# A change to a kernel

A Trainium2 kernel in raw Bass. Each change is traced through the code before it is run; then its result is given, and at the end why.

## The inputs

From the reference program:

~~~python
D_MODEL = 1024
BATCH = 1
SEQ = 128
DEPTH = 2
DEC_BATCH = 1
DEC_SEQ = 512
PAST_LEN = 128
GRID_W = 64
HY_W = 256
HY_ORDER = 2
N_BANDS = 8
POS_EMB = 1 + 2 * N_BANDS
FILT_HID = 64
N_HEADS = 8
Q_LORA = 256
KV_LORA = 128
NOPE_DIM = 64
ROPE_DIM = 32
V_DIM = 64
ROPE_BASE = 10000.0
Q_BLOCK = 128
FN_GROUPS = 4
FN_GROUP_W = 64
FN_W = FN_GROUPS * FN_GROUP_W
N_BRANCH = 3
D_FF = 2816
EPS = 1e-6
IN_COLS = 3 * HY_W + Q_LORA + KV_LORA + ROPE_DIM + FN_W + N_BRANCH * D_MODEL
kernel_name = 'hybrid_hyena_mla_fnet_diffusion_step'
_drawn_inputs = setup_inputs
def setup_inputs(seed: int = 0) -> dict:
    key = jax.random.key(seed)
    ks = jax.random.split(key, 32)
    f32 = jnp.float32
    def nrm(k, shape, scale=1.0):
        return jax.random.normal(k, shape, f32) * scale
    D = D_MODEL
    return {
        'x_prompt': nrm(ks[0], (BATCH, SEQ, D)),
        'x_sample': nrm(ks[1], (DEC_BATCH, DEC_SEQ, D)),
        'cache_ckv': nrm(ks[2], (DEC_BATCH, DEPTH, PAST_LEN, KV_LORA)),
        'cache_krope': nrm(ks[3], (DEC_BATCH, DEPTH, PAST_LEN, ROPE_DIM)),
        'c': nrm(ks[4], (DEC_BATCH, D)),
        'c_ctx': nrm(ks[5], (D,)),
        'w_ada': nrm(ks[6], (DEPTH, D, 9 * D), 0.5 * D ** -0.5),
        'b_ada': nrm(ks[7], (DEPTH, 9 * D), 0.01),
        'norm_g': 1.0 + nrm(ks[8], (DEPTH, 3, D), 0.05),
        'w_ffn_up': nrm(ks[9], (DEPTH, 2, D, 2 * D_FF), D ** -0.5),
        'w_ffn_down': nrm(ks[10], (DEPTH, 2, D_FF, D), D_FF ** -0.5),
        'w_in': nrm(ks[11], (DEPTH, D, IN_COLS), D ** -0.5),
        'hy_conv_w': nrm(ks[12], (DEPTH, 3, 3 * HY_W), 3 ** -0.5),
        'hy_conv_b': nrm(ks[13], (DEPTH, 3 * HY_W), 0.01),
        'hy_filt_w1': nrm(ks[14], (DEPTH, POS_EMB, FILT_HID), POS_EMB ** -0.5),
        'hy_filt_b1': nrm(ks[15], (DEPTH, FILT_HID), 0.1),
        'hy_filt_w2': nrm(ks[16], (DEPTH, FILT_HID, FILT_HID), FILT_HID ** -0.5),
        'hy_filt_b2': nrm(ks[17], (DEPTH, FILT_HID), 0.1),
        'hy_filt_w3': nrm(ks[18], (DEPTH, FILT_HID, 2 * HY_ORDER * HY_W), FILT_HID ** -0.5),
        'hy_skip': nrm(ks[19], (DEPTH, HY_ORDER, HY_W), 0.5),
        'w_hy_out': nrm(ks[20], (DEPTH, HY_W, D), HY_W ** -0.5),
        'q_norm_g': 1.0 + nrm(ks[21], (DEPTH, Q_LORA), 0.05),
        'w_qb': nrm(ks[22], (DEPTH, Q_LORA, N_HEADS * (NOPE_DIM + ROPE_DIM)), Q_LORA ** -0.5),
        'kv_norm_g': 1.0 + nrm(ks[23], (DEPTH, KV_LORA), 0.05),
        'w_kvb': nrm(ks[24], (DEPTH, KV_LORA, N_HEADS * (NOPE_DIM + V_DIM)), KV_LORA ** -0.5),
        'w_mla_o': nrm(ks[25], (DEPTH, N_HEADS * V_DIM, D), (N_HEADS * V_DIM) ** -0.5),
        'w_fnet': nrm(ks[26], (DEPTH, FN_W, D), FN_W ** -0.5),
        'w_out': nrm(ks[27], (DEPTH, D, D), D ** -0.5),
        'final_g': 1.0 + nrm(ks[28], (D,), 0.05),
    }
def setup_inputs(seed=0):
    import zlib
    import numpy as np
    out = dict(_drawn_inputs(seed))
    spreads = {}
    factors = {'cache_ckv': 8.0,
     'cache_krope': 8.0,
     'b_ada': 3.813,
     'hy_conv_b': 23.735,
     'hy_filt_b1': 6.957,
     'hy_filt_b2': 5.897,
     'q_norm_g': 8.0}
    for name, (base, spread) in spreads.items():
        noise = np.random.default_rng([zlib.crc32(name.encode()), seed]).standard_normal(out[name].shape)
        drawn = base * np.exp(spread * noise) if base else spread * noise
        out[name] = __import__('jax').numpy.asarray(drawn.astype(out[name].dtype))
    for name, factor in factors.items():
        out[name] = (out[name] * factor).astype(out[name].dtype)
    return out
~~~

## The kernel

This version passes the check below. Parts that the changes do not touch are left out, as marked.

~~~python
import math
from contextlib import ExitStack
from itertools import accumulate
import numpy as np
import concourse.bass as bass
import concourse.mybir as mybir
F32 = mybir.dt.float32
F32R = mybir.dt.float32r
ALU = mybir.AluOpType
ACT = mybir.ActivationFunctionType
AX = mybir.AxisListType
P = 128
D = 1024
KT = D // P
# ... lines 15 to 22 left out
HEADS = 8
NOPE, ROPE, VD = 64, 32, 64
# ... lines 25 to 58 left out
LAYER_KINDS = FFN_KINDS + ["mix"] * 6 + ["kept"] * 10 + (["heads"] + ["gate"] * 3) * 4 + ["proj"] * 4 + ["out"] * 4 + FFN_KINDS
# ... lines 60 to 65 left out
TABLE_OF = {KINDS.index("kept", LAYER_AT[l]) + i: t for l in range(DEPTH) for i, t in enumerate(TABLE_ORDER)}
PREPARE_OF = dict(zip([p for p, kind in enumerate(KINDS) if kind == "prepare"], PREPARED.values()))
PROJ_AT = [KINDS.index("proj", LAYER_AT[l]) for l in range(DEPTH)]
ROUNDED = list(accumulate(kind != "kept" for kind in KINDS))
# ... lines 70 to 76 stand in the diff
ADA_STEP = with_tables(ADA_LAYER, 0) + ADA_LAYER
def walk(n, first=False, last=False):
    steps = [(i, j) for i in range(n) for j in range(2)]
    if first:
# ... lines 81 to 84 left out
def turn_of(n, first=False):
    return [(i, 1 if first and i in (1, 2) else 0) for i in range(n)]
def head_order():
# ... lines 88 to 103 left out
    done, first, fills, out, busy = {}, {}, 0, [], []
    for at, (what, n) in enumerate(order):
        if what == "F":
            panel = fills // 8 // 3 * 4 + 1 + fills // 8 % 3
            first.setdefault(panel, at)
            done[panel] = at
            fills += 1
        elif what == "Q" and n % 2 == 0:
            first[n // 2 * 4] = at
        elif what == "V":
            done[n * 4] = at
        elif what == "P":
            busy.append((order.index(("T", 5 * n + 3)), at))
    rounds, splits, last = {}, {}, 0
    for panel in range(2, 18):
        last = max(last, done.get(panel - 3, -2) + ROUND_LAG)
# ... lines 120 to 122 left out
        assert last + 3 < first.get(panel, len(order) + 9)
        rounds.setdefault(min(last, len(order) - 1), []).append(panel)
# ... lines 125 to 128 left out
        assert split < first.get(panel, len(order) + 9)
        splits.setdefault(min(split, len(order) - 1), []).append(panel)
    fills = 0
    for at, (what, n) in enumerate(order):
        out.append((what, fills if what == "F" else n))
        fills += what == "F"
        out += [("R", panel) for panel in rounds.get(at, [])] + [("L", panel) for panel in splits.get(at, [])]
    assert fills == 2 * 2 * 24
    return out
# ... lines 138 to 148 stand in the diff
FILTERS += [step for f in range(5) for step in (("forward", 0, f), ("channels", f))] + [("low_sums",)]
TURNS = [("turn", 0), ("channels", 0), ("channels", 1), ("forward", 0, 0), ("channels", 2), ("forward", 0, 1)]
# ... lines 151 to 157 left out
    def __call__(self, sem, k=1):
# ... lines 159 to 162 left out
def program(nc, x, w_ada, w_up, w_down, w_mix, w_qkv, w_gate, w_proj, w_out, tables, small, cst_in, cvec, feats, par,
            w_first, c_cols, y_out, ckv_out, krope_out):
    ctx = ExitStack()
    with ctx:
        def sem(name):
            return ctx.enter_context(nc.semaphore(name))
        base = (nc.sbuf_base + 63) // 64 * 64
        def place(at, *specs):
            out = []
            for name, shape, dt in specs:
                out.append(nc.alloc_sbuf_tensor_at(name, shape, dt, offset=at))
                at += 4 * int(np.prod(shape[1:]))
                at = (at + 31) // 32 * 32
            return out, at
        (h, raw, whi), at = place(base, ("h", [P, KT, T], F32), ("raw", [P, SLOTS, PANEL], F32), ("whi", [P, SLOTS, PANEL], F32R))
        (wlo,), _ = place(base + 4 * KT * T, ("wlo", [P, SLOTS, PANEL], F32R))
        SM0 = at
        (smh, sml, cs_t, pr, ada, gm), at = place(
# ... lines 181 to 189 left out
        N0 = at
        (nh, nl), at = place(N0, ("n_hi", [P, KT, T], F32R), ("n_lo", [P, KT, T], F32R))
        W0 = at
# ... lines 193 to 199 stand in the diff
        (fqp,), _ = place(X0 + 4 * (16 * P + 20 * HYW + NSM), ("freq_pairs", [P, 2, 2, 2 * HYW], F32))
        (mz0, mz20, mk0, mr0), _ = place(
            W0, ("start_sin_h", [P, T], F32), ("start_sin_z", [P, T], F32), ("start_sin_k", [P, T], F32), ("start_sin_r", [P, T], F32))
        ada_rows = pieces[0:2, 0, :]
        (asd0, fqo), _ = place(W0, ("start_taps_abs", [P, 2, 2 * HYW], F32), ("freq_out", [P, 2, 2 * HYW], F32))
        (hid20, ab0), _ = place(base + 4 * KT * T + 4 * (2 * SLOTS - 1) * PANEL,
                                ("start_filter_hidden", [P, T], F32), ("start_abs_taps0", [P, 5, HYW], F32))
        (ft0,), _ = place(base + 4 * KT * T + 4 * (2 * SLOTS - 1) * PANEL + 4 * T, ("start_features", [P, T], F32))
        (qa, kvr, krr), A0 = place(W0, ("q_low", [P, 2, T], F32), ("kv_low", [P, T], F32), ("k_rope_h2", [P, T], F32))
        (qnh, qnl), _ = place(W0, ("qn_hi", [P, 2, T], F32R), ("qn_lo", [P, 2, T], F32R))
# ... lines 210 to 213 left out
        (hid2,), _ = place(H0, ("filter_hidden", [P, T], F32))
# ... lines 215 to 218 left out
        (fnh,), _ = place(X0, ("fnet_in_hi", [P, 2, T], F32R))
        (fah, fal), _ = place(N0, ("fnet_mid_hi", [P, 5, 512], F32R), ("fnet_mid_lo", [P, 5, 512], F32R))
        (fnl,), _ = place(XL, ("fnet_in_lo", [P, 2, T], F32R))
        (mz, mz2), _ = place(X0 + 6 * XT, ("sin_h", [P, T], F32), ("sin_z", [P, T], F32))
        (mk, mr), _ = place(XL + 6 * XT, ("sin_k", [P, T], F32), ("sin_r", [P, T], F32))
        (ab,), _ = place(X0 + 6 * XT, ("abs_taps", [P, 5, HYW], F32))
        (sd,), _ = place(XL + 6 * XT, ("taps", [P, 2, 2 * HYW], F32))
        (asd,), _ = place(X0 + 2 * XT, ("taps_abs", [P, 2, 2 * HYW], F32))
        (fh0, fl0), _ = place(base, ("filter0_hi", [P, 5, 2 * HYW], F32R), ("filter0_lo", [P, 5, 2 * HYW], F32R))
        (fh1, fl1, fq0, fq1), _ = place(
            N0, ("filter1_hi", [P, 5, 2 * HYW], F32R), ("filter1_lo", [P, 5, 2 * HYW], F32R),
            ("filter0_freq", [P, 5, 2 * HYW], F32), ("filter1_freq", [P, 5, 2 * HYW], F32))
        fhs, fls, fqs = (fh0, fh1), (fl0, fl1), (fq0, fq1)
        (uh, ul, art), _ = place(base, ("u_hi", [P, 5, HYW], F32R), ("u_lo", [P, 5, HYW], F32R), ("att_scaled", [P, 3, T], F32))
        (yh,), _ = place(X0 + 2 * XT, ("spec_hi", [P, 10, HYW], F32R))
        (yl,), _ = place(XL + 2 * XT, ("spec_lo", [P, 10, HYW], F32R))
        (asq_q,), _ = place(X0 + 6 * XT, ("att_sq_q", [P, 2, T], F32))
        (asq_kv,), _ = place(XL + 6 * XT, ("att_sq_kv", [P, T], F32))
        (krt0,), _ = place(XL, ("k_rope_tmp", [P, TL], F32))
        (pth, ptl), _ = place(base, ("probs_t_hi", [P, 5, TL], F32R), ("probs_t_lo", [P, 5, TL], F32R))
        (vh, vl, krt), _ = place(SM0, ("v_hi", [P, KEYS], F32R), ("v_lo", [P, KEYS], F32R), ("q_rope_tmp", [P, TL], F32))
# ... lines 240 to 242 left out
        (qh,), _ = place(X0 + 6 * XT, ("q_hi", [P, 2, T], F32R))
        (ql,), _ = place(XL + 6 * XT, ("q_lo", [P, 2, T], F32R))
        gate_out, _ = place(CS0, ("gate_out0", [P, T], F32), ("gate_out1", [P, T], F32))
        (pch, pcl), _ = place(PR0 + 4000, ("ctx_probs_hi", [P, TC], F32R), ("ctx_probs_lo", [P, TC], F32R))
        khs, kls = (kh, kh1), (kl, kl1)
        assert max(end1, end2, end3, end4) <= nc.sbuf_usable_end
        (gb, yc, prod), _ = place(W0, ("gates", [P, 3, 3, T], F32), ("mixed", [P, 2, T], F32), ("branch", [P, T], F32))
        tps = ctx.enter_context(nc.psum_tensor("tile_psum", [P, 2, 2, 512], F32))
        mps = ctx.enter_context(nc.psum_tensor("misc_psum", [P, 2, 2, 512], F32))
# ... lines 252 to 264 left out
        ccs = lrs
        junk = tn[:, :, :].rearrange("p a t -> p (a t)")[:, 0:D]
        def probs(n):
            return prm("w3", 0, T) if n % 3 == 2 else pm[:, n % 3, :]
        def smat(ap, at, n=P):
# ... lines 270 to 276 stand in the diff
        tile_done = [sem(f"tile_done{s}") for s in range(2)]
        tile_free = [sem(f"tile_free{s}") for s in range(2)]
        misc_done = [sem(f"misc_done{s}") for s in range(2)]
        misc_free = [sem(f"misc_free{s}") for s in range(2)]
        dve_own = sem("dve_own")
# ... lines 282 to 291 left out
        back = [sem(f"n_back{half}") for half in range(2)]
# ... lines 293 to 331 left out
            def tile(self):
                s, self.tiles = self.tiles % 2, self.tiles + 1
                return Slot(s, tile_done[s], tile_free[s], self.due)
# ... lines 335 to 339 left out
        def _(pe):
# ... lines 341 to 358 left out
            def panel():
# ... lines 360 to 370 left out
            def tile():
                return taken(slots.tile()).s
# ... lines 373 to 384 left out
            def gemm(p, b0, hi, lo, k0, n, each=None, low=False):
# ... lines 386 to 397 left out
                ins.then_inc(t.done, 1)
# ... lines 399 to 412 left out
            def pair(i, j, n, hi, lo, each=None, mid=None):
# ... lines 414 to 431 left out
                ins.then_inc(t.done, 1)
# ... lines 433 to 440 left out
            def spread(j):
# ... lines 442 to 446 left out
                ins.then_inc(m.done, 1)
# ... lines 448 to 457 left out
            def end(steps, n, hi, lo):
                for i, j in steps[-6:]:
                    early = (i, j) == (1, 1)
# ... lines 461 to 492 left out
            def mlp(n, features, hidden):
                if n == 0:
                    pe.wait_ge(feat_in, due(feat_in, 16))
                    pe.wait_ge(par_in, due(par_in, 16))
                    filter_mlp(prm("w1"), features, 17)
                else:
                    pe.wait_ge(sin_out, due(sin_out))
                    filter_mlp(prm("w2"), hidden, FHID, P)
                    due(sin_out)
            def raw_taps(o, t, hidden):
                if (o, t) == (0, 0):
                    pe.wait_ge(hid_on, due(hid_on))
                m = misc()
                pe.matmul(mps[:, m, 0, :], hidden[:, t * P:(t + 1) * P], prm("w3", o * 512, (o + 1) * 512), start=True, stop=True)\
                    .then_inc(misc_done[m], 1)
            def l1_norms(ab):
                pe.wait_ge(abs_ready, due(abs_ready, 5))
                m = misc()
                for c in range(2):
                    for g, ts in enumerate((range(4), range(4, 5))):
                        at_ = 2 * (2 * c + g)
                        for t in ts:
                            ins = pe.matmul(mps[:, m, 0, at_:at_ + 2], ab[:, t, c * P:(c + 1) * P], ones[:, 0:2],
                                            start=t == ts[0], stop=t == ts[-1])
                ins.then_inc(misc_done[m], 1)
            def first_filter(o, f):
# ... lines 519 to 524 left out
                for odd in range(2 if f < 4 else 1):
                    for part, sm in enumerate((SM_C, SM_S)):
# ... lines 527 to 530 left out
                                ins = pe.matmul(out, tb0[:, part, t, f * P:(f + 1) * P], sd0[:, o, t, a:a + HYW],
                                                start=t == 2 * odd, stop=t == 2 * odd + 1)
                        else:
# ... lines 534 to 553 stand in the diff
            def first_sums():
                token_sums(0)
# ... lines 556 to 562 stand in the diff
            spread(0)
            spread(1)
            for l in range(DEPTH):
                ffn(l == 0)
                begin(walk(6, first=True), from_norm(), False, KT, nh, nl)
                def taps(o, t):
                    raw_taps(o, t, hid2)
                def norms(o):
                    l1_norms(ab)
                for i in range(3, 6):
                    p = panel_hi()
                    gemm(p, 0, nh, nl, 0, KT, None, True)
                    if l and i < 5:
                        mlp(i - 3, ft, mz)
                    elif l:
                        taps(0, 2)
                        taps(0, 3)
                    gemm(p, KT, nh, nl, 0, KT)
                    if l and i == 4:
                        taps(0, 0)
                        taps(0, 1)
                if l:
                    taps(0, 4)
# ... lines 586 to 606 left out
                def to_channels_lo(p, part, ts, w_of):
                    panel_lo(p)
                    for c in range(2):
# ... lines 610 to 612 left out
                        if part == 1:
                            ins.then_inc(ts[c].done, 1)
# ... lines 615 to 618 left out
                def channels(t):
# ... lines 620 to 624 left out
                    ins.then_inc(m.done, 1)
# ... lines 626 to 641 left out
                def to_freq(o, f, m, ps, hi, lo, cols):
# ... lines 643 to 656 left out
                    ins.then_inc(m.done, 1)
                def filter_(o, f):
# ... lines 659 to 675 left out
                    ins.then_inc(m.done, 1)
                def combine(o, f):
# ... lines 678 to 696 left out
                def low_sums():
# ... lines 698 to 704 left out
                    ins.then_inc(m.done, 1)
# ... lines 706 to 723 left out
                keys, vals, turned = [None] * HEADS, None, None
# ... lines 725 to 742 left out
                for what, n in HEAD_ORDER:
                    h_, qt = n // 5, n % 5
                    s = panel0 + n // 2 * 4
                    if what == "Q":
# ... lines 747 to 753 left out
                        ins.then_inc(t.done, 1)
                    elif what == "K":
                        keys[n] = m = taken(slots.misc())
                        ks = [slice(0, KEYS // 2), slice(KEYS // 2, KEYS)]
                        mm3([mps[:, m.s, j, 0:KEYS // 2] for j in range(2)], blk(s, 4 + n % 2),
                            [(ckh[:, j], ckl[:, j]) for j in ks], True, True).then_inc(m.done, 1)
                    elif what == "V":
# ... lines 761 to 766 left out
                        ins.then_inc(m.done, 1)
# ... lines 768 to 781 left out
                    elif what == "T":
                        turned = t = taken(slots.head_tile())
# ... lines 784 to 786 left out
                        ins.then_inc(t.done, 1)
                    elif what == "P":
# ... lines 789 to 795 left out
                        mm3([tps[:, t.s, 1, 0:TC]], (vh[:, TL:T], vl[:, TL:T]), [(pch[:, :], pcl[:, :])], True, True)\
                            .then_inc(t.done, 1)
# ... lines 798 to 817 left out
        def _(sp):
            due = Due()
            at, tiles_in = [0], [0]
            def ada_load(n):
                for _ in range(n):
                    t = tiles_in[0]
                    if t == DEPTH * ADA_TILES:
                        return
                    tiles_in[0] += 1
                    if t < ADA_DOTS:
                        if t >= 4:
                            sp.wait_ge(ada_used, t - 3)
                        sp.dma_start(early[:, t % 4, :], w_ada[t]).then_inc(early_in[t % 4], 16)
                    elif t < ADA_EARLY:
                        pass
                    else:
                        sp.wait_ge(ada_used, t - 1)
                        sp.dma_start(adaw[:, t % 2, :], w_ada[t]).then_inc(ada_in[t % 2], 16)
            def load(src):
# ... lines 837 to 839 left out
                if p >= SLOTS and KINDS[p - SLOTS] == "prepare":
                    sp.wait_ge(table_kept[PREPARE_OF[p - SLOTS]], 32)
                elif p >= SLOTS:
                    sp.wait_ge(*freed[p - SLOTS])
                if KINDS[p] == "kept":
                    sp.wait_ge(table_kept[TABLE_OF[p]], 32)
                    sp.dma_start(whi[:, s, :].bitcast(F32), t_keep[TABLE_OF[p], 0]).then_inc(loaded[s], 16)
                    sp.dma_start(wlo[:, s, :].bitcast(F32), t_keep[TABLE_OF[p], 1]).then_inc(low_loaded[s], 16)
                else:
                    sp.dma_start(raw[:, s, 0:cols], src).then_inc(loaded[s], 16)
                if p == 1:
                    ada_load(ADA_EARLY - 4)
                if p >= 2:
                    ada_load(ADA_STEP[p - 2])
                if KINDS[p + 1:p + 2] == ["prepare"]:
                    load(tables[PREPARE_OF[p + 1]])
            def ffn(l, f):
                at_up = (l * 2 + f) * HT
                for c, n in enumerate(CHUNKS):
                    for i in range(n):
                        load(w_up[at_up + i])
                        if f == 1 and c == 0 and i == 0:
                            sp.wait_ge(c_kept, 16)
                            sp.wait_ge(y_done, KT * (l + 1))
                            sp.dma_start(cb[:, :, :], c_keep).then_inc(c_back, 16)
                    at_up += n
                    wd = w_down[0] if n == 8 else w_down[1]
# ... lines 867 to 877 stand in the diff
                    load(w_mix[l * 6 + i])
                for t in TABLE_ORDER:
# ... lines 880 to 889 left out
            for j in range(2):
                for k in range(KT):
                    sp.wait_ge(y_ready, j * KT + k + 1)
                    sp.dma_start(y_out[:, k, j * TH:(j + 1) * TH], h[:, k, j * TH:(j + 1) * TH]).then_inc(stored, 16)
            sp.wait_ge(stored, 2 * 16 * KT + DEPTH * 16)
            sp.wait_ge(krope_stored, DEPTH * 16)
# ... lines 896 to 938 left out
        def _(act):
# ... lines 940 to 942 left out
            def round_panel():
                p = at[0]
                at[0] += 1
                if p < len(KINDS) and KINDS[p] != "kept":
                    r, cols = p % SLOTS, WIDTH.get(KINDS[p], PANEL)
                    act.wait_ge(loaded[r], 16 * (p // SLOTS + 1))
                    act.activation(whi[:, r, 0:cols], raw[:, r, 0:cols], ACT.Copy).then_inc(hi_ready, 1)
# ... lines 950 to 955 left out
            def seen(slot):
                act.wait_ge(slot.done, slot.done_at)
                return slot
            def tile():
                return seen(slots.tile())
# ... lines 961 to 968 left out
            def root(out, width, m, ready):
                act.activation(halves(out), mps[:, m.s, :, 0:TH], ACT.Sqrt, bias=eps, scale=1.0 / width).then_inc(ready, 1)
            hi_made = [0]
            def token_root(j):
# ... lines 973 to 975 left out
                act.activation(rs[:, 3 * j:3 * j + 3], mps[:, m, 0, 0:6:2], ACT.Sqrt, bias=eps, scale=1.0 / D).then_inc(rms_out, 1)
# ... lines 977 to 1018 left out
            def ffn(norm, last):
                for c, n in enumerate(CHUNKS):
                    for i, j in walk(n, first=c == 0):
# ... lines 1022 to 1025 left out
                        act.activation(xh[:, i, tok], hf[:, i % 2, tok], ACT.Copy).then_inc(hid_hi, 1)
                        if (i, j) in turn_of(n, first=c == 0):
                            round_panel()
# ... lines 1029 to 1037 left out
            def split_hi(out, src, ready=op_hi):
                act.activation(out, src, ACT.Copy).then_inc(ready, 1)
# ... lines 1040 to 1044 left out
            def first_taps(o, t):
                slots.misc()
                act.wait_ge(taps_ready, due(taps_ready))
                act.activation(asd0[:, (5 * o + t) % 2, :], sd0[:, o, t, :], ACT.Abs).then_inc(abs_on, 1)
# ... lines 1049 to 1057 stand in the diff
                    if o:
                        act.wait_ge(fq_kept[f], 32)
                    act.activation(fqp[:, f, 1, :], tps[:, m.s, 1, :], ACT.Copy).then_inc(odd_out, 1)
                    first_slots[o, f] = m
                    return
                act.activation(fqo[:, o, :], tps[:, m.s, 0, :], ACT.Copy).then_inc(m.free, 1)
# ... lines 1064 to 1079 stand in the diff
                else:
                    act.wait_ge(x_in, due(x_in, 16))
                square(m)
            W3 = PAR["w3"][0]
            act.dma_start(ft0[0:17, :], feats[0:17, :]).then_inc(feat_in, 16)
            act.dma_start(ccs[:, :], c_cols).then_inc(cols_in, 16)
# ... lines 1086 to 1094 left out
            act.activation(ccs[:, :], ccs[:, :], ACT.Silu).then_inc(cols_on, 1)
# ... lines 1096 to 1098 left out
            act.dma_start(c_keep, cb[:, :, :]).then_inc(c_kept, 16)
            sin(0, hid20, mz0, mr0)
# ... lines 1101 to 1113 stand in the diff
            for b in range(4):
                act.wait_ge(fq_kept[b], 64 if b < 2 else 16)
            for l in range(DEPTH):
# ... lines 1117 to 1121 left out
                def hyena_in(j):
                    t = tile()
                    for c in range(2):
                        for bank, c0, c1, t0, t1, g in SEGMENTS[1:] if j else SEGMENTS[:1]:
                            ins = act.activation(upad[:, c, t0 + 1 + 2 * g:t1 + 1 + 2 * g], tps[:, t.s, c, c0:c1], ACT.Copy)
                            ins.then_inc(t.free if c and g == j else conv_in, 1)
                def q_in(j):
                    t = tile()
                    for c in range(2):
                        ins = act.activation(qa[:, c, j * TH:(j + 1) * TH], tps[:, t.s, c, 0:TH], ACT.Copy)
                    ins.then_inc(t.free, 1)
                norm_slot = []
                def taps(o, t):
# ... lines 1135 to 1138 left out
                def norms(o):
# ... lines 1140 to 1184 left out
                act.activation(halves(kvr[:, :]), tile2(t), ACT.Copy).then_inc(t.free, 1)
# ... lines 1186 to 1192 left out
                act.activation(halves(krr[FHID:P, :]), tps[FHID:P, t.s, :, 0:TH], ACT.Copy).then_inc(t.free, 1)
# ... lines 1194 to 1202 left out
                def filter_(o, f):
                    m = tile()
                    if f == 4:
                        act.activation(fqs[o][:, f, :], tps[:, m.s, 0, :], ACT.Copy).then_inc(m.free, 1)
                    else:
                        act.activation(fqs[o][:, f + 2, :], tps[:, m.s, 1, :], ACT.Copy).then_inc(odd_out, 1)
                def combine(o, f):
# ... lines 1210 to 1287 left out
                def gate_job(q):
# ... lines 1289 to 1291 left out
                    act.activation(gate_out[q // 2 % 2][:, q % 2 * TH:(q % 2 + 1) * TH], tps[:, 1, q % 2, 0:TH], ACT.Copy).then_inc(fill_free, 1)
                for what, n in HEAD_ORDER:
                    h_, qt = n // 5, n % 5
                    if what == "Q":
# ... lines 1296 to 1298 left out
                        act.activation(qf[R, TL:T], tps[R, t.s, 1, TL - TH:TH], ACT.Copy).then_inc(q_copy, 1)
# ... lines 1300 to 1324 left out
                    elif what == "P":
                        t = seen(slots.head_tile())
                        rows = slice((n % 2) * VD, (n % 2 + 1) * VD)
# ... lines 1328 to 1351 left out
        def _(dve):
            due = Due()
            slots = Slots(due)
            at, tiles_done, made = [0], [0], [0]
# ... lines 1356 to 1372 left out
            def seen(slot):
                dve.wait_ge(slot.done, slot.done_at)
                return slot
            def tile():
                return seen(slots.tile())
# ... lines 1378 to 1385 left out
            def add_square():
                dve.wait_ge(sq_out, due(sq_out))
                dve.tensor_tensor(acc[:, :], acc[:, :], sq[:, :], ALU.add).then_inc(sq_used, 1)
                dve.wait_ge(sq_used, due(sq_used))
# ... lines 1390 to 1396 left out
            def normalise(layer, i, j, m, ks):
# ... lines 1398 to 1411 left out
                for k in ks:
                    if k != ks[-1]:
                        coming.append(scale(k + 1))
                    t, made = coming.pop(0)
                    dve.wait_ge(t_ready, made)
# ... lines 1417 to 1431 left out
            def ada_tiles(n):
                for _ in range(n):
                    t = tiles_done[0]
                    if t == DEPTH * ADA_TILES:
                        return
                    tiles_done[0] += 1
                    if t < ADA_EARLY:
                        w, arrived = early[:, t % 4, :], early_in[t % 4]
# ... lines 1440 to 1442 left out
                    if t:
                        dve.wait_ge(ada_half, t if t < ADA_EARLY else t - (ADA_EARLY - ADA_DOTS))
                    dve.scalar_tensor_tensor(out=junk, in0=w, scalar=1.0, in1=cb[:, 0, :], op0=ALU.mult, op1=ALU.mult,
                                             accum_out=ada[:, t, 0:1]).then_inc(ada_half, 1)
                    dve.scalar_tensor_tensor(out=w, in0=w, scalar=1.0, in1=cb[:, 1, :], op0=ALU.mult, op1=ALU.mult,
                                             accum_out=ada[:, t, 1:2]).then_inc(ada_used, 1)
            def section(layer, j):
                sec = slice(layer * ADA_TILES + 8 * j, layer * ADA_TILES + 8 * j + 8)
                b_ada = cst("b_ada")[:, sec].unsqueeze(2).broadcast_to([P, 8, 2])
                dve.wait_ge(ada_used, sec.stop)
                own(dve.tensor_tensor(ada[:, sec, :], ada[:, sec, :], b_ada, ALU.add))
                if j % 3 == 1:
                    i = 8 * (j // 3)
                    ng = cst("norm_g")[:, layer * 24 + i:layer * 24 + i + 8].unsqueeze(2).broadcast_to([P, 8, 2])
                    own(dve.scalar_tensor_tensor(out=gm[:, i:i + 8, :], in0=ada[:, sec, :], scalar=1.0, in1=ng,
                                                 op0=ALU.add, op1=ALU.mult))
                elif j in (2, 8):
                    own(dve.tensor_scalar(ada[:, sec, :], ada[:, sec, :], 0.5, None, ALU.mult))
            def ada_step(n):
                for _ in range(n):
# ... lines 1463 to 1471 stand in the diff
                dve.wait_ge(sq_out, due(sq_out, 2))
                if i == 0:
# ... lines 1474 to 1481 left out
            def update(section, i, j):
                t = tile()
                for m in range(2):
                    for a, b, g in HALVES[j]:
                        hs = h[:, 2 * i + m, a:b]
                        ins = dve.scalar_tensor_tensor(out=hs, in0=tps[:, t.s, m, a - j * TH:b - j * TH],
                                                       scalar=ada[:, l * ADA_TILES + 8 * section + 2 * i + m, g:g + 1],
# ... lines 1489 to 1491 left out
            def into_h(section, plan):
                for i, j in walk(4):
                    update(section, i, j)
                    if j == 0:
                        split_panel()
                        ada_step(plan[i])
                    catch_up(j)
            def into_h_last(section, plan, layer, norm):
# ... lines 1500 to 1513 left out
                m0 = open_norm(0)
# ... lines 1515 to 1530 left out
            def ffn(f, norm, m1, last):
                plan = ADA_PLAN[f]
                for c, n in enumerate(CHUNKS):
# ... lines 1534 to 1550 left out
                    if c == 2:
                        m1 = into_h_last(2 if f == 0 else 8, plan[n:], *last)
# ... lines 1553 to 1559 left out
            def mlp(n, z, k_, r):
                m, bias = misc(), prm(("b1", "b2")[n])
                magic, c1 = 1.5 * 2 ** 23, 6.28125
                F = slice(0, P if n else FHID)
                dve.tensor_scalar(halves(z[F, :]), mps[F, m.s, :, 0:TH], bias[F, :], None, ALU.add).then_inc(m.free, 1)
                dve.wait_ge(m.free, m.free_at)
                own(dve.tensor_scalar(k_[F, :], z[F, :], 1 / (2 * math.pi), magic, ALU.mult, ALU.add))
                own(dve.tensor_scalar(k_[F, :], k_[F, :], magic, None, ALU.subtract))
                own(dve.scalar_tensor_tensor(out=r[F, :], in0=k_[F, :], scalar=-c1, in1=z[F, :], op0=ALU.mult, op1=ALU.add))
                own(dve.scalar_tensor_tensor(out=r[F, :], in0=k_[F, :], scalar=-(2 * math.pi - c1), in1=r[F, :],
                                             op0=ALU.mult, op1=ALU.add))
                dve.tensor_scalar(r[F, :], r[F, :], 3.1415925, -3.1415925, ALU.min, ALU.max).then_inc(sin_in, 1)
# ... lines 1572 to 1581 left out
            def made_taps(out, t, m):
                dve.tensor_tensor(out.rearrange("p (a c) -> p a c", a=2), mps[:, m.s, 0, :].rearrange("p (a c) -> p a c", a=2),
# ... lines 1584 to 1590 left out
            def first_taps(o, t):
                made_taps(sd0[:, o, t, :], t, misc())
                for i in ([t - 1] if t else []) + ([t] if t == 4 else []):
                    both = asd0[:, (5 * o + i) % 2, :]
                    dve.wait_ge(abs_on, due(abs_on))
# ... lines 1596 to 1603 stand in the diff
                dve.tensor_scalar(iv, mps[:, m.s, 0, 0:8:2], EPS, None, ALU.add).then_inc(m.free, 1)
                dve.wait_ge(m.free, m.free_at)
# ... lines 1606 to 1610 left out
            mlp(0, mz20, mk0, mr0)
            dve.wait_ge(w3_in, 16)
            turn_signs()
            dve.wait_ge(silu_out, due(silu_out))
# ... lines 1615 to 1625 stand in the diff
            def first_filter(o, f):
                first_slots[o, f] = slots.tile()
            def both_halves(m, low, high):
                dve.wait_ge(odd_out, due(odd_out))
                own(dve.tensor_tensor(low, tps[:, m.s, 0, :], high, ALU.add))
# ... lines 1631 to 1640 stand in the diff
            opened = []
            def first_sums():
# ... lines 1643 to 1649 stand in the diff
            normalise(0, 0, 0, m0, range(KT))
            split_panel()
            for l in range(DEPTH):
                m1 = ffn(0, (l, 0), m1, (l, 1))
# ... lines 1654 to 1664 left out
                normalise(l, 1, 1, m1, range(4))
                t10 = slots.tile()
                normalise(l, 1, 1, m1, range(4, KT))
# ... lines 1668 to 1719 left out
                def taps(o, t):
# ... lines 1721 to 1731 left out
                def combine(o, f):
# ... lines 1733 to 1805 left out
                def low_spread():
                    for rows, k0, g in (((kvr[:, :],), 2, "kv_g"), ((qa[:, 0, :], qa[:, 1, :]), 0, "q_g")):
                        m = misc()
                        for i, src in enumerate(rows):
                            dve.scalar_tensor_tensor(out=art[:, k0 + i, :], in0=src, scalar=prm(g, i, i + 1),
                                                     in1=flat(mps, m.s)[:, 0:T], op0=ALU.mult, op1=ALU.mult).then_inc(low_ready, 1)
# ... lines 1812 to 1841 left out
                for what, n in HEAD_ORDER:
# ... lines 1843 to 1887 left out
                    elif what == "P":
                        t = seen(slots.head_tile())
                        rows = slice((n % 2) * VD, (n % 2 + 1) * VD)
# ... lines 1891 to 1910 left out
                m1 = into_h_last(5, [0] * 4, l, 2)
                m1 = ffn(1, (l, 2), m1, (l + 1, 0))
            finish(1, m1)
def transform_tables():
# ... lines 1915 to 1920 left out
    def panel(m):
# ... lines 1922 to 1963 left out
def blocks(w):
    k, m = w.shape
    return w.reshape(k // P, P, m // P, P).transpose(0, 2, 1, 3)
def as_panel(bs):
    return np.concatenate(bs, axis=1)
def feature_major(a):
    return np.ascontiguousarray(a.T.reshape(-1, P, a.shape[0]).transpose(1, 0, 2))
# ... lines 1971 to 1977 stand in the diff
    down, at = [], 0
    for n in CHUNKS:
        d = inp["w_ffn_down"][:, :, at * P:(at + n) * P].reshape(DEPTH, 2, n, P, 4, 2, P)
        down.append(d.transpose(0, 1, 4, 3, 5, 2, 6).reshape(DEPTH, 2, 4, P, 2 * n * P))
        at += n
    w_down8 = np.stack(down[:2], axis=2).reshape(DEPTH * 2 * 8, P, PANEL)
    w_down6 = down[2].reshape(DEPTH * 2 * 4, P, 2 * 6 * P)
    w_mix, w_qkv, w_gate, w_proj, w_out, par = [], [], [], [], [], []
    for l in range(DEPTH):
        w = inp["w_in"][l]
        zero = np.zeros((D, NOPE), f)
# ... lines 1989 to 1992 left out
        qb, kvb = inp["w_qb"][l].reshape(2, P, HEADS, QK), inp["w_kvb"][l].reshape(P, HEADS, NOPE + VD)
# ... lines 1994 to 2000 left out
        ys = [blocks(inp[n][l]) for n in ("w_hy_out", "w_mla_o", "w_fnet")]
# ... lines 2002 to 2006 left out
        wo = blocks(inp["w_out"][l])
# ... lines 2008 to 2055 left out
~~~

## The check

Each version is built for the chip and then run in the instruction-level simulator with its race detector on. The run must end, and the outputs must be finite and agree with the reference within bounds. A version can fail by a data race, a semaphore race, a deadlock, NaN or inf, wrong values, a read of memory that it has not written, or a refusal by the build. The simulator fills memory that was never written with NaN and refuses most reads of bytes that still belong to an earlier tile.

## Change 1, to the kernel above

~~~diff
--- before.py
+++ after.py
@@ -70,7 +70,7 @@
 LOW_ARRIVED = [16 * sum(KINDS[q] == "kept" for q in range(p % SLOTS, p + 1, SLOTS)) for p in range(len(KINDS))]
 WIDTH = {"heads": 7 * P, "down6": 12 * P}
 ADA_EARLY = 16
-ADA_DOTS = 12
+ADA_DOTS = 8
 ADA_PLAN = [[0, 0, 2, 2, 1, 1, 1, 1] + [1] * 4 + [2] * 8 + [2, 2, 1, 1] + [2] * 6 + [1, 1, 0, 0],
             [0, 0, 2, 2, 1, 1, 1, 1] + [0] * 4 + [1] * 8 + [0] * 4 + [1] * 6 + [1, 1, 0, 0]]
 ADA_LAYER = ADA_PLAN[0] + [0] * (len(LAYER_KINDS) - 2 * len(FFN_KINDS)) + ADA_PLAN[1]
@@ -138,11 +138,12 @@
 ROUND_LAG = 5
 HEAD_ORDER = head_order()
 PROJECTIONS = [(1, 2, 4), (2, 6, 2), (0, 0, 2)]
-FIRST_ORDER = [("taps", 0, t) for t in range(5)] + [("taps", 1, 0), ("turned",), ("taps", 1, 1)]
-FIRST_ORDER += [("filter", 0, 0), ("taps", 1, 2), ("filter", 0, 1), ("combine", 0, 0), ("taps", 1, 3), ("filter", 0, 4)]
-FIRST_ORDER += [("combine", 0, 1), ("taps", 1, 4), ("filter", 1, 0), ("norms", 0), ("norms", 1), ("add_squares", 0, 2), ("ada",)]
-FIRST_ORDER += [("combine", 1, 0), ("add_squares", 2, 4), ("filter", 1, 1), ("ada",), ("add_squares", 4, 6), ("combine", 1, 1), ("ada",)]
-FIRST_ORDER += [("add_squares", 6, 8), ("sums",), ("filter", 1, 4)]
+FIRST_ORDER = [("taps", 0, 0), ("rows", 1), ("taps", 0, 1), ("ada",), ("taps", 0, 2), ("rows", 2), ("taps", 0, 3), ("ada",), ("taps", 0, 4)]
+FIRST_ORDER += [("rows", 3), ("taps", 1, 0), ("rows_out",), ("taps", 1, 1), ("filter", 0, 0), ("turned",), ("taps", 1, 2), ("ada",)]
+FIRST_ORDER += [("filter", 0, 1), ("combine", 0, 0), ("taps", 1, 3), ("filter", 0, 4), ("combine", 0, 1), ("taps", 1, 4), ("kept", 0, 0)]
+FIRST_ORDER += [("filter", 1, 0), ("kept", 0, 1), ("add_square", 0), ("ada",), ("add_square", 1), ("norms", 0), ("norms", 1), ("combine", 1, 0)]
+FIRST_ORDER += [("filter", 1, 1), ("add_square", 2), ("ada",), ("add_square", 3), ("kept", 1, 0), ("combine", 1, 1), ("add_square", 4), ("panel",)]
+FIRST_ORDER += [("add_square", 5), ("ada",), ("add_square", 6), ("add_square", 7), ("sums",), ("kept", 1, 1), ("filter", 1, 4)]
 FILTERS = [("filter", 0, 0), ("norms", 0), ("taps", 1, 0), ("taps", 1, 1), ("combine", 0, 0), ("filter", 0, 1), ("taps", 1, 2)]
 FILTERS += [("taps", 1, 3), ("combine", 0, 1), ("filter", 0, 4), ("taps", 1, 4), ("turn", 0), ("filter", 1, 0), ("norms", 1), ("squares",)]
 FILTERS += [("combine", 1, 0), ("filter", 1, 1), ("combine", 1, 1), ("filter", 1, 4)]
@@ -193,7 +194,7 @@
         (sg, hf, acc, sq, tn, cb, adaw), end1 = place(
             W0, ("gate_act", [P, 2, T], F32), ("hidden", [P, 2, T], F32), ("sq_sum", [P, T], F32),
             ("squares", [P, T], F32), ("scaled", [P, 2, T], F32), ("c_rows", [P, 2, D], F32), ("w_ada", [P, 2, D], F32))
-        (early, pieces), _ = place(N0, ("w_ada_early", [P, 4, D], F32), ("w_ada_rows", [P, KT, 4 * P], F32))
+        (early, pieces), _ = place(N0, ("w_ada_early", [P, 4, D], F32), ("w_ada_rows", [P, 4, 8 * P], F32))
         (ab1,), _ = place(N0 + 4 * 8 * D, ("start_abs_taps1", [P, 5, HYW], F32))
         (tb0, sd0, smraw), _ = place(
             X0, ("start_tables", [P, 2, 4, 2 * P], F32), ("start_taps", [P, 2, 5, 2 * HYW], F32), ("small_raw", [P, NSM], F32))
@@ -270,7 +271,8 @@
             return ap[:, at:at + n]
         loaded, low_loaded = [sem(f"panel_loaded{s}") for s in range(SLOTS)], [sem(f"panel_low_loaded{s}") for s in range(SLOTS)]
         hi_ready, lo_ready = sem("panel_hi_ready"), sem("panel_lo_ready")
-        early_in, piece_in = [sem(f"ada_early_in{k}") for k in range(4)], [sem(f"ada_rows_in{k}") for k in range(2)]
+        early_in, piece_in = [sem(f"ada_early_in{k}") for k in range(4)], [sem(f"ada_rows_in{k}") for k in range(4)]
+        rows_used = sem("ada_rows_used")
         cols_in, cols_on, turned_out, w3_in = sem("c_cols_in"), sem("c_cols_silu"), sem("ada_turned"), sem("w3_in")
         ada_in, ada_used = [sem(f"ada_in{k}") for k in range(2)], sem("ada_used")
         ada_half = sem("ada_half_done")
@@ -534,20 +536,24 @@
                             ins = pe.matmul(out, smraw[:, sm:sm + P], sd0[:, o, 4, a:a + HYW], start=True, stop=True)
                 ins.then_inc(m.done, 1)
             mlp(0, ft0, mz0)
+            mlp(1, ft0, mz0)
             rows = taken(slots.tile())
             pe.wait_ge(cols_on, 1)
-            def row_products(half):
-                pe.wait_ge(piece_in[half], 16)
-                for k in range(4 * half, 4 * half + 4):
-                    ins = pe.matmul(tps[0:2, rows.s, 0, :], ccs[:, 2 * k:2 * k + 2], pieces[:, k, :], start=k == 0, stop=k == KT - 1)
-                return ins
+            def row_products(i):
+                pe.wait_ge(piece_in[i], 16)
+                for k in (2 * i, 2 * i + 1):
+                    for bank in range(2):
+                        ins = pe.matmul(tps[0:2, rows.s, bank, :], ccs[:, 2 * k:2 * k + 2], pieces[:, k % 4, bank * 512:(bank + 1) * 512],
+                                        start=k == 0, stop=k == KT - 1)
+                if i == 3:
+                    ins.then_inc(rows.done, 1)
+                else:
+                    ins.then_inc(rows_used, 1)
             row_products(0)
-            mlp(1, ft0, mz0)
-            row_products(1).then_inc(rows.done, 1)
             def turn_rows():
                 pe.wait_ge(rows.free, rows.free_at)
                 m = misc()
-                for i in range(4):
+                for i in range(8):
                     ins = pe.matmul(mps[:, m, 0, 2 * i:2 * i + 2], ada_rows[:, i * P:(i + 1) * P], ident[0:2, 0:2], start=True, stop=True)
                 ins.then_inc(misc_done[m], 1)
             pe.wait_ge(consts_in, due(consts_in, 16))
@@ -556,7 +562,8 @@
                 token_sums(1)
             def nothing(*which):
                 pass
-            first = {"combine": nothing, "add_squares": nothing, "ada": nothing, "taps": lambda o, t: raw_taps(o, t, hid20), "norms": lambda o: l1_norms((ab0, ab1)[o]),
+            first = {"combine": nothing, "add_square": nothing, "ada": nothing, "kept": nothing, "rows_out": nothing, "panel": nothing,
+                     "rows": row_products, "taps": lambda o, t: raw_taps(o, t, hid20), "norms": lambda o: l1_norms((ab0, ab1)[o]),
                      "filter": first_filter, "sums": first_sums, "turned": turn_rows}
             for what, *which in FIRST_ORDER:
                 first[what](*which)
@@ -867,11 +874,14 @@
                     row = (l * 2 + f) * 8 + 4 * c if n == 8 else (l * 2 + f) * 4
                     for i in range(4):
                         load(wd[row + i])
-            for half in range(2):
-                sp.dma_start(pieces[:, 4 * half:4 * half + 4, :], w_first[4 * half:4 * half + 4].rearrange("k p c -> p k c"))\
-                    .then_inc(piece_in[half], 16)
-                ada_load(1)
-            ada_load(2)
+            for i in range(4):
+                if i > 1:
+                    sp.wait_ge(rows_used, i - 1)
+                sp.dma_start(pieces[:, 2 * i % 4:2 * i % 4 + 2, :], w_first[2 * i:2 * i + 2].rearrange("k p c -> p k c"))\
+                    .then_inc(piece_in[i], 16)
+                if i < 2:
+                    ada_load(1 + i)
+            ada_load(1)
             for l in range(DEPTH):
                 ffn(l, 0)
                 for i in range(6):
@@ -1049,9 +1059,6 @@
                 if (o, t) == (1, 0):
                     act.wait_ge(small_in, due(small_in, 16))
                     split_hi(smh[:, :], smraw[:, :], small_hi)
-                elif (o, t) == (1, 4):
-                    round_panel()
-                    round_panel()
             def first_filter(o, f):
                 m = tile()
                 if f < 4:
@@ -1064,16 +1071,18 @@
                 act.wait_ge(m.free, m.free_at)
                 act.dma_start(fq_keep[o, f], fqo[:, o, :]).then_inc(fq_kept[2 + o], 16)
             first_slots = {}
-            def first_combine(o, f):
+            def first_kept(o, f):
                 m = first_slots[o, f]
                 act.wait_ge(m.free, m.free_at)
                 for half in range(2):
                     act.dma_start(fq_keep[o, f + 2 * half], fqp[:, f, half, :]).then_inc(fq_kept[f], 16)
-            def add_squares(m0, m1):
-                for m in range(m0, m1):
-                    next_square(m)
-                if m1 == KT:
+            def one_square(m):
+                next_square(m)
+                if m == KT - 1:
                     due(sq_used)
+            def first_panel():
+                round_panel()
+                round_panel()
             def next_square(m):
                 if m:
                     act.wait_ge(sq_used, due(sq_used))
@@ -1101,13 +1110,15 @@
             sin(1, hid20, mz0, mr0)
             def first_turned():
                 slots.misc()
-            t = tile()
-            act.activation(ada_rows[:, :], tps[0:2, t.s, 0, :], ACT.Copy).then_inc(t.free, 1)
+            def rows_out():
+                t = tile()
+                act.activation(ada_rows.rearrange("p (b c) -> p b c", b=2), tps[0:2, t.s, :, :], ACT.Copy).then_inc(t.free, 1)
             def first_sums():
                 token_root(0)
                 token_root(1)
             first = {"taps": first_taps, "norms": lambda o: slots.misc(), "filter": first_filter, "sums": first_sums,
-                     "turned": first_turned, "combine": first_combine, "add_squares": add_squares, "ada": lambda: None}
+                     "turned": first_turned, "combine": lambda o, f: None, "kept": first_kept, "add_square": one_square, "ada": lambda: None,
+                     "rows": lambda i: None, "rows_out": rows_out, "panel": first_panel}
             for what, *which in FIRST_ORDER:
                 first[what](*which)
             norm_hi(0, 0, 0, range(KT))
@@ -1463,9 +1474,10 @@
                     ada_tiles(1)
                     if tiles_done[0] == ADA_DOTS:
                         tiles_done[0] = ADA_EARLY
+                        dve.wait_ge(ada_used, ADA_DOTS)
                         dve.sem_inc(ada_used, ADA_EARLY - ADA_DOTS)
-                    if tiles_done[0] % 8 == 0 and tiles_done[0] > made[0]:
-                        made[0] = tiles_done[0]
+                    while made[0] + 8 <= tiles_done[0]:
+                        made[0] += 8
                         section((made[0] - 1) // ADA_TILES, (made[0] - 1) % ADA_TILES // 8)
             def sum_squares(i, j):
                 tok = slice(j * TH, (j + 1) * TH)
@@ -1596,8 +1608,6 @@
                     dve.tensor_tensor((ab0, ab1)[o][:, i, :], both[:, 0:HYW], both[:, HYW:], ALU.max).then_inc(abs_ready, 1)
                 if (o, t) == (1, 0):
                     small_lo()
-                elif o or t % 2:
-                    ada_step(1)
             def norms(o):
                 m = misc()
                 iv = inv[:, 4 * o:4 * o + 4]
@@ -1615,11 +1625,10 @@
             ada_step(1)
             mlp(1, mz20, mk0, mr0)
             filter_hidden(hid20)
-            ada_step(1)
             slots.tile()
             def first_turned():
                 m = misc()
-                dve.tensor_copy(ada[:, ADA_DOTS:ADA_EARLY, :].rearrange("p t g -> p (t g)"), mps[:, m.s, 0, 0:8]).then_inc(m.free, 1)
+                dve.tensor_copy(ada[:, ADA_DOTS:ADA_EARLY, :].rearrange("p t g -> p (t g)"), mps[:, m.s, 0, 0:2 * (ADA_EARLY - ADA_DOTS)]).then_inc(m.free, 1)
                 dve.wait_ge(m.free, m.free_at)
             dve.wait_ge(consts_in, due(consts_in, 16))
             first_slots = {}
@@ -1631,10 +1640,9 @@
                 dve.tensor_tensor(high, tps[:, m.s, 0, :], high, ALU.subtract).then_inc(m.free, 1)
             def first_combine(o, f):
                 both_halves(first_slots[o, f], fqp[:, f, 0, :], fqp[:, f, 1, :])
-            def add_squares(m0, m1):
-                for m in range(m0, m1):
-                    add_square()
-                if m1 == KT:
+            def one_square(m):
+                add_square()
+                if m == KT - 1:
                     dve.sem_inc(sum_ready, 1)
                     dve.sem_inc(sum_ready, 1)
                     split_panel()
@@ -1643,7 +1651,8 @@
                 opened.extend([open_norm(0), open_norm(1)])
                 ada_step(1)
             first = {"taps": first_taps, "norms": norms, "filter": first_filter, "sums": first_sums, "turned": first_turned,
-                     "combine": first_combine, "add_squares": add_squares, "ada": lambda: ada_step(1)}
+                     "combine": first_combine, "kept": lambda o, f: None, "add_square": one_square, "ada": lambda: ada_step(1),
+                     "rows": lambda i: None, "rows_out": lambda: None, "panel": lambda: None}
             for what, *which in FIRST_ORDER:
                 first[what](*which)
             m0, m1 = opened
@@ -1971,7 +1980,7 @@
 def lay_out(inp):
     f = np.float32
     swap = np.concatenate([np.arange(8, 16), np.arange(8), np.arange(24, 32), np.arange(16, 24)])
-    w_first = inp["w_ada"][0][:, ADA_DOTS * P:ADA_EARLY * P].reshape(KT, P, 4 * P)
+    w_first = inp["w_ada"][0][:, ADA_DOTS * P:ADA_EARLY * P].reshape(KT, P, 8 * P)
     w_ada = inp["w_ada"].reshape(DEPTH, D, ADA_TILES, P).transpose(0, 2, 3, 1).reshape(DEPTH * ADA_TILES, P, D)
     up = inp["w_ffn_up"].reshape(DEPTH, 2, KT, P, 2, HT, P)
     w_up = up.transpose(0, 1, 5, 3, 4, 2, 6).reshape(DEPTH * 2 * HT, P, PANEL)
~~~

### Trace

1. Hunks in order.
   - `ADA_DOTS` goes from 12 to 8.
   - `FIRST_ORDER` is rewritten with `rows`, `rows_out`, `kept`, `add_square` and `panel`.
   - `pieces` becomes [P, 4, 1024].
   - `piece_in` has four semaphores; `rows_used` is new.
   - PE: `row_products(i)` uses two banks, `mlp(1)` comes first, and `turn_rows` makes eight products.
   - SP: four piece loads reuse two pairs of slots.
   - ACT: panel rounding moves to `panel`, the kept DMAs to `first_kept`, the row copy to `rows_out`.
   - DVE: `ada_step` waits before its `sem_inc` and loops over sections; `first_turned` copies 16 values.
   - Host: `w_first` is 1024 columns wide.

2. Space and host layout. `pieces` had 8\*512 = 4096 floats and now has 4\*1024 = 4096, so it still spans N0+16384 to N0+32768. `ab1` starts at N0+4\*8\*1024 = N0+32768. Columns 8\*128 to 16\*128 of layer 0 are 1024 wide, which matches `reshape(KT, P, 8 * P)`. Each DMA moves [128, 2, 1024] on both sides.

3. Can a piece overwrite data that PE still reads? `2 * i % 4` gives 0, 2, 0, 2.
   - i=2 waits `rows_used` >= 1, raised by the last matmul of `row_products(0)`, which read slots 0 and 1.
   - i=3 waits for 2, raised after slots 2 and 3 were read.
   - PE reads `k % 4`: k=4,5 give 0,1 and k=6,7 give 2,3, behind `piece_in[2]` and `piece_in[3]`.
   - The Trainium skill's TensorE page says matmuls complete in program order, so one increment on the last covers the group. Each piece has its own semaphore at 16. This closes.

4. PSUM for the rows. Banks 0 and 1 of `rows.s` (slot 0) each hold one group with `start=k == 0`, over k=0..7. The skill's PSUM page makes the clear apply per bank, so the two groups do not disturb each other. Taps go to `mps`. The next tile, filter (0,0), takes slot 1; filter (0,1) takes slot 0 after `rows_out` frees it. Each output is 512 fp32, one bank.

5. `rows_out` writes `pieces[0:2, 0, :]`, now 1024 wide. Could it hit a read of slot 0? ACT waits on `rows.done`, incremented in `row_products(3)` after k=4 read slot 0 and after piece 2 landed. Its view [2, 2, 512] equals the source shape. `turn_rows` waits `rows.free`, then reads eight 128-column slices and writes columns 0 to 15. DVE copies 16 values into `ada[:, 8:16, :]` as (t, g): product i fills columns 2i and 2i+1, tile 8+i. This matches the host columns.

6. Are all 8 dots taken? One `ada_step(1)` precedes `mlp(1)`. `FIRST_ORDER` has `ada` after taps (0,1), (0,3), (1,2), and after add_square 0, 2 and 5: six. `first_sums` adds one. The total is 8. At the eighth, `tiles_done` is set to 16; DVE waits `ada_used` >= 8, then adds 8. The `while` runs section(0,0), waiting for 8, and section(0,1), waiting for 16. Without the new wait, the sequencer's +8 could satisfy section 0 early; the line `dve.wait_ge(ada_used, ADA_DOTS)` closes that. Both sections precede `normalise(0, 0, 0, ...)`. The tile copy of step 5 came earlier and was waited through `m.free`.

7. SP's early loads: i=0 loads tile 0, i=1 loads tiles 1 and 2, then tile 3 follows piece 3. `load` of panel 1 calls `ada_load(12)`: tiles 4 to 7 wait for `ada_used` 1 to 4, tiles 8 to 15 pass. Tile 16 waits for 15, met after the +8 at 16. On DVE, tile 16 waits `ada_half` >= 16-8 = 8, equal to the dots made. A later tile t waits t-8, consistent.

8. Deadlock? SP needs `rows_used` 1, which needs PE's `mlp(1)`, then `cols_on`; ACT issues `sin(1)` without waiting for rows now. `rows_used` 2 needs taps (0,0) and piece 1, which SP sends before any wait. DVE's second and third dots use tiles 1 and 2, already sent. Its fourth needs tile 3, sent after `rows_used` reaches 2, which PE raises right after taps (0,0). Panels 0 and 1 are issued before SP's `ada_used` waits, so `panel` can finish, and DVE's first `split_panel` is at square 7, after it. No cycle appears.

9. Filter slots: (0,0) slot 1, (0,1) slot 0, (0,4) slot 1, (1,0) slot 0, (1,1) slot 1, (1,4) slot 0. Their frees come from combine (0,0), combine (0,1), ACT's (0,4) copy, combine (1,0) and combine (1,1), and each reuse stands later than the matching free in the common order. (1,4) reuses slot 0 after combine (1,0).

10. `fqp` against its DMAs. `kept 0 0` precedes `filter 1 0`, which waits `fq_kept[0]` >= 32 before ACT writes the odd half and raises `odd_out` to 3. Combine (1,0) waits for 3 before writing the even half, so both DMA reads are over. `kept 0 1` precedes `filter 1 1` likewise; combine (1,1) waits for 4. All four kept steps run, so the final waits for 64 are met. `first_kept` waits `m.free` for its own combine, including `kept 1 1` after the sums.

11. Misc slots. Each engine takes misc for taps, turned and norms in the same list order; `rows`, `kept` and `panel` take none. All three dictionaries hold every name. The `asd0` and abs handshake in `first_taps` keeps its taps order, and `both` is still behind `abs_on`.

12. Squares: `one_square` runs m=0..7 once on each side, with ACT waiting `sq_used` for m>0 and `due(sq_used)` dropped once at 7, as the counts need. `acc` starts at W0+10240 and `sq` after it, beyond `asd0`, `fqo` (ending at W0+8192) and the sine scratch (ending at W0+10240). The initial value of `acc` lies in lines left out; the calls on it keep their order.

13. N0 reuse: `norm_hi` covers `early` and row 0 of `pieces`. The last dot is complete by the wait for 8, and the `turn_rows` read is complete before DVE's copy. Both precede the scaled values that ACT awaits.

14. No fault follows from the printed lines. The riskiest access is the second filling of `pieces`, closed by `sp.wait_ge(rows_used, i - 1)`; next is the jump of `ada_used`, closed by the added wait. The forecast is a pass, with a small reserve for lines left out.

Verdict before the run: it passes the check (chance of passing: 87 in 100).

### Result

The version passed the check. It also gave the right result on a Trainium2 chip.

## Why change 1 passed

A near version failed with a data race:

~~~text
RaceCondition: Single-core race (core 0)
READ(ada_t_57) without proper synchronization with prior op WRITE(ada_t_57) which is DVE instruction #77, but this READ is only synchronized with DVE instructions through #73.
[cut]
~~~

From that version to this one:

~~~diff
--- before.py
+++ after.py
@@ -1475,4 +1475,5 @@
                     if tiles_done[0] == ADA_DOTS:
                         tiles_done[0] = ADA_EARLY
+                        dve.wait_ge(ada_used, ADA_DOTS)
                         dve.sem_inc(ada_used, ADA_EARLY - ADA_DOTS)
                     while made[0] + 8 <= tiles_done[0]:
~~~

The easiest place to break was the jump of `ada_used`. With `ADA_DOTS` at 8, the eighth dot is followed at once by `dve.sem_inc(ada_used, ADA_EARLY - ADA_DOTS)`, an increment of 8, and then by section 0, whose wait is `dve.wait_ge(ada_used, sec.stop)` with `sec.stop` equal to 8. The jump alone can meet that wait while dots are still in flight.

The added `dve.wait_ge(ada_used, ADA_DOTS)` lets the jump happen only after all eight dots have counted. The near version lacks just this line, and its run reported a READ of `ada_t_57` after the WRITE by DVE instruction #77, synchronized only through #73. The message does not name the reader; it is likely the bias add in `section`, which reads the `ada` columns that the dots write through `accum_out`.

The kernel before the change had no such wait. There section 0 ran at 8 tiles, before any jump, and section 1 waited for 16, which 12 dots plus a jump of 4 reach only when every dot has finished.

The deciding rule is that a count stands for completed work only if the increments that can run ahead of that work cannot bring the count to the waited value before the work itself has counted. The PSUM skill page says a sequencer increment waits for dispatch of earlier instructions, not their completion; the message confirms the gap here.

The trace in hindsight. The forecast was right. Step 6 decided it: it counted eight dots, ran both sections by hand, and named the added wait as the line that stops the +8 from meeting section 0 early. The near version's run confirms that hazard. Step 14 ranked the refill of `pieces` above it, but both were closed by the right lines. The pass settles, for this run, the left-out initial value of `acc` in step 12 and the reserve for unprinted lines in step 14.

To carry over. When a constant change moves a bulk semaphore increment next to a wait on the same semaphore, check whether the increment alone can reach the waited value before the engine instructions it stands beside have completed.
